# A change to a kernel

A Trainium2 kernel in Tile for eight cores. Each change is traced through the code before it is run; then its result is given, and at the end why.

## The inputs

From the reference program:

~~~python
D_MODEL = 1024
BATCH = 1
SEQ = 1024
DEPTH = 1
GRID_W = 64
N_HEADS = 8
HEAD_DIM = 64
ATTN_WIDTH = N_HEADS * HEAD_DIM
CONV_WIDTH = D_MODEL // 2
CONV_K = 3
WIN_ROWS_MAX = 8
WIN_COLS = 16
Q_COL_BLOCK = 16
KEY_COL_SPAN = 32
D_FF = 4 * D_MODEL
EPS = 1e-6
NEG_INF = -1e30
PROJ_SPLITS = [ATTN_WIDTH, ATTN_WIDTH, ATTN_WIDTH, CONV_WIDTH, CONV_WIDTH, CONV_WIDTH, D_MODEL]
PROJ_WIDTH = 3 * ATTN_WIDTH + 3 * CONV_WIDTH + 2 * D_MODEL
kernel_name = "hybrid_natten2d_shortconv_gated_encoder"
_drawn_inputs = setup_float32
def setup_float32(seed: int = 0) -> dict:
    key = jax.random.key(0)
    ks = jax.random.split(key, 16)
    f32 = jnp.float32
    def nrm(k, shape, scale):
        return jax.random.normal(k, shape, f32) * scale
    return {
        "x": nrm(ks[0], (BATCH, SEQ, D_MODEL), 1.0),
        "norm1_g": 1.0 + nrm(ks[1], (DEPTH, D_MODEL), 0.02),
        "w_in": nrm(ks[2], (DEPTH, D_MODEL, PROJ_WIDTH), D_MODEL ** -0.5),
        "q_norm_g": 1.0 + nrm(ks[3], (DEPTH, HEAD_DIM), 0.02),
        "k_norm_g": 1.0 + nrm(ks[4], (DEPTH, HEAD_DIM), 0.02),
        "rpb": nrm(ks[5], (DEPTH, N_HEADS, 2 * WIN_ROWS_MAX - 1, 2 * WIN_COLS - 1), 0.5),
        "conv_w": nrm(ks[6], (DEPTH, CONV_K, CONV_WIDTH), CONV_K ** -0.5),
        "w_attn_branch": nrm(ks[7], (DEPTH, ATTN_WIDTH, D_MODEL), ATTN_WIDTH ** -0.5),
        "w_conv_branch": nrm(ks[8], (DEPTH, CONV_WIDTH, D_MODEL), CONV_WIDTH ** -0.5),
        "w_o": nrm(ks[9], (DEPTH, D_MODEL, D_MODEL), D_MODEL ** -0.5),
        "norm2_g": 1.0 + nrm(ks[10], (DEPTH, D_MODEL), 0.02),
        "w_mlp_in": nrm(ks[11], (DEPTH, D_MODEL, D_FF), D_MODEL ** -0.5),
        "w_mlp_out": nrm(ks[12], (DEPTH, D_FF, D_MODEL), D_FF ** -0.5),
    }
def setup_float32(seed=0):
    import zlib
    import numpy as np
    out = dict(_drawn_inputs(seed))
    spreads = {}
    factors = {'norm1_g': 2.842, 'q_norm_g': 22.906, 'k_norm_g': 28.354, 'norm2_g': 12.19, 'rpb': 34.065}
    for name, (base, spread) in spreads.items():
        noise = np.random.default_rng([zlib.crc32(name.encode()), seed]).standard_normal(out[name].shape)
        drawn = base * np.exp(spread * noise) if base else spread * noise
        out[name] = __import__('jax').numpy.asarray(drawn.astype(out[name].dtype))
    for name, factor in factors.items():
        out[name] = (out[name] * factor).astype(out[name].dtype)
    return out
def setup_inputs():
    return {k: jnp.asarray(v).astype(jnp.bfloat16) for k, v in setup_float32(0).items()}
~~~

## The kernel

This version passes the check below.

~~~python
import contextlib
from concourse import bass, mybir
from concourse.libnrt import (
    PhysicalAddress,
    get_dma_mask_from_physical,
    logical_to_physical_core_id,
)
BF = mybir.dt.bfloat16
F32 = mybir.dt.float32
ALU = mybir.AluOpType
ACT = mybir.ActivationFunctionType
AX = mybir.AxisListType
PSUM = bass.MemoryType.PSUM
DRAM = bass.MemoryType.DRAM
GROUP = [list(range(8))]
ARMS = 256
EPS = 1e-6
NEG = -1e30
def input_shard_spec():
    eight = ("core_a", "core_b", "hbm")
    return {
        "x": (None, eight, None),
        "rpb": (None, eight, None, None),
        "conv_w": (None, None, eight),
        "w_mlp_in": (None, None, "hbm"),
        "w_mlp_out": (None, "hbm", None),
    }
def phys(arm, rank):
    lg = arm.logical - arm.logical % 8 + rank
    return logical_to_physical_core_id(lg, arm.node_id_4, trn_type="TRN2")
def bits(mask):
    return [e for e in range(16) if mask >> e & 1]
def kernel(tc, ins, outs):
    nc = tc.nc
    with contextlib.ExitStack() as es:
        build(tc, nc, ins, outs, es)
def build(tc, nc, ins, outs, es):
    x = ins["x"][0]
    w_in = ins["w_in"][0]
    out = outs[0][0]
    w_mi = ins["w_mlp_in"][0]
    w_mo = ins["w_mlp_out"][0]
    cst = es.enter_context(tc.tile_pool(name="cst", bufs=1))
    wts = es.enter_context(tc.tile_pool(name="wts", bufs=1))
    act = es.enter_context(tc.tile_pool(name="act", bufs=1))
    wrk = es.enter_context(tc.tile_pool(name="wrk", bufs=2))
    sml = es.enter_context(tc.tile_pool(name="sml", bufs=4))
    dram = es.enter_context(tc.tile_pool(name="scr", bufs=1, space=DRAM))
    ps = es.enter_context(tc.tile_pool(name="ps", bufs=8, space=PSUM))
    E = mybir.EngineType
    man = contextlib.ExitStack()
    man.enter_context(tc.manual_schedule(engines={E.PE, E.Activation, E.DVE, E.Pool, E.SP}))
    xall = act.tile([128, 4, 8, 256], BF, name="xall")
    msall3 = act.tile([128, 8, 2], F32, name="msall")
    msall = msall3[:, :, 0]
    rs = msall3[:, :, 1]
    oown = act.tile([128, 8, 64], BF, name="oown")
    yown = act.tile([128, 4, 128], BF, name="yown")
    npeer = act.tile([128, 8, 128], BF, name="npeer")
    prec = act.tile([128, 1024], BF, name="prec")
    chunks = ((0, 256), (256, 512), (512, 768), (768, 1024))
    gaths = []
    for i, (c0, c1) in enumerate(chunks):
        gath = act.tile([128, 8, c1 - c0], BF, name=f"gath{i}")
        gaths.append(gath)
    cc = es.enter_context(
        tc.collective(
            replica_groups=GROUP,
            shared_outs=[xall[:], msall3[:], oown[:], yown[:], npeer[:], prec[:]] + [g[:] for g in gaths],
            sems=15,
        )
    )
    xo = cst.tile([128, 1024], BF, name="xo")
    nc.sync.dma_start(xo[:, 0:512], x[:, 0:512])
    nc.scalar.dma_start(xo[:, 512:1024], x[:, 512:1024])
    pr1 = cst.tile([8, 128], BF, name="pr1")
    prm = cst.tile([24, 128], BF, name="prm")
    prq = cst.tile([2, 128], BF, name="prq")
    rp = cst.tile([15, 128], BF, name="rp")
    warm = cst.tile([128, 512], BF, name="warm")
    nc.vector.memset(warm[:], 0.0)
    nc.vector.memset(rp[:], 0.0)
    nc.vector.memset(prq[:], 0.0)
    nc.vector.memset(prm[:], 0.0)
    warm1 = cst.tile([128, 1], BF, name="warm1")
    nc.vector.memset(warm1[:], 1.0)
    onesb = cst.tile([128, 128], BF, name="onesb")
    nc.vector.memset(onesb[:], 1.0)
    onesf = cst.tile([64, 128], F32, name="onesf")
    nc.vector.memset(onesf[:], 1.0)
    mhalf = cst.tile([128, 8], F32, name="mhalf")
    nc.vector.memset(mhalf[:], -0.5)
    tiny = cst.tile([128, 1], F32, name="tiny")
    nc.vector.memset(tiny[:], 0.0)
    pid_sp = nc.sync.partition_id()
    pid_act = nc.scalar.partition_id()
    wqkv = wts.tile([128, 8, 192], BF, name="wqkv")
    wcv = wts.tile([128, 8, 192], BF, name="wcv")
    src = w_in[:, 0:3072].rearrange("(k p) (s n) -> p k s n", p=128, s=6)
    for k in range(8):
        eng = nc.scalar if k % 2 == 0 else nc.sync
        pid = pid_act if k % 2 == 0 else pid_sp
        eng.dma_start(
            wqkv[:, k, :].rearrange("p (s j) -> p s j", s=3),
            src[:, k, 0:3, bass.ds(pid * 64, 64)],
        )
    dummy = cst.tile([128, 1], F32, name="dummy")
    nc.scalar.activation(dummy[:], tiny[:], ACT.Exp)
    idf = cst.tile([128, 128], F32, name="idf")
    nc.gpsimd.memset(idf[:], 0.0)
    nc.gpsimd.affine_select(out=idf[:], in_=idf[:], compare_op=ALU.not_equal, fill=1.0, base=0, pattern=[[-1, 128]], channel_multiplier=1)
    nc.gpsimd.dma_start(pr1[:], ins["norm1_g"][0].rearrange("(k p) -> k p", p=128))
    nc.gpsimd.dma_start(rp[:, 48:79], ins["rpb"][0, 0])
    idb = cst.tile([128, 128], BF, name="idb")
    nc.vector.tensor_copy(idb[:], idf[:])
    wscr = dram.tile([15, 128], BF, name="wscr")
    def keep_warm(n):
        pw = ps.tile([128, 512], F32, name="ps")
        for _ in range(n):
            nc.tensor.matmul(pw[:], warm[:, 0:128], warm[:], start=True, stop=True)
    keep_warm(4)
    xoT = act.tile([128, 8, 128], BF, name="xoT")
    for h in range(4):
        pu = ps.tile([128, 2, 128], BF, name="ps")
        for k in range(2):
            nc.tensor.transpose(pu[:, k, :], xo[:, (h * 2 + k) * 128 : (h * 2 + k + 1) * 128], idb[:])
        nc.vector.tensor_copy(xoT[:, 2 * h : 2 * h + 2, :], pu[:])
    keep_warm(2)
    pp0 = ps.tile([128, 8], BF, name="ps")
    nc.tensor.transpose(pp0[:], pr1[:], idb[0:8, 0:8])
    keep_warm(3)
    g1 = cst.tile([128, 8], F32, name="g1")
    nc.vector.tensor_copy(g1[:], pp0[:])
    junk2 = cst.tile([128, 512], BF, name="junk2")
    ssa = cst.tile([128, 1], F32, name="ssa")
    ssb = cst.tile([128, 1], F32, name="ssb")
    msb = cst.tile([128, 1], F32, name="msb")
    mro = cst.tile([128, 2], F32, name="mro")
    rso = mro[:, 1:2]
    def gather_part(h):
        inc = cc.remote_dma_broadcast_einops(
            xall[:, h], xoT[:, h * 2 : h * 2 + 2, :].rearrange("p k n -> p (k n)"), remote_sem=cc.sems[(8, 9, 13, 14)[h]], repeat="R p f -> S p R f"
        )
        cc.wait_inc(cc.sems[(8, 9, 13, 14)[h]], inc, acquire=[xall[:, h]])
    gather_part(0)
    nc.gpsimd.dma_start(wscr[:], rp[:])
    msk = cst.tile([128, 64], F32, name="msk")
    mskb = cst.tile([128, 64], BF, name="mskb")
    nc.gpsimd.memset(msk[:], 0.0)
    gather_part(1)
    for h in (0, 64):
        nc.gpsimd.affine_select(out=msk[h : h + 64, 0:48], in_=msk[h : h + 64, 0:48], compare_op=ALU.is_ge, fill=NEG, base=8, pattern=[[1, 48]], channel_multiplier=-1)
    nc.vector.tensor_tensor_reduce(junk2[:], xo[:, 0:512], xo[:, 0:512], 1.0, 0.0, ALU.mult, ALU.add, ssb[:])
    for k in range(2):
        nc.vector.tensor_scalar(wqkv[:, k, :], wqkv[:, k, :], g1[:, k : k + 1], None, ALU.mult)
    nc.vector.tensor_tensor_reduce(junk2[:], xo[:, 512:1024], xo[:, 512:1024], 1.0, ssb[:], ALU.mult, ALU.add, ssa[:])
    nc.vector.tensor_scalar(mro[:, 0:1], ssa[:], 1.0 / 1024, EPS, ALU.mult, ALU.add)
    for k in range(2, 8):
        nc.vector.tensor_scalar(wqkv[:, k, :], wqkv[:, k, :], g1[:, k : k + 1], None, ALU.mult)
    nc.gpsimd.tensor_tensor(rso, mro[:, 0:1], mhalf[:, 0:1], ALU.pow)
    inc = cc.remote_dma_broadcast_einops(msall3[:], mro[:], remote_sem=cc.sems[10], repeat="R p f -> S p R f")
    cc.wait_inc(cc.sems[10], inc, acquire=[msall3[:]])
    gather_part(2)
    tok0 = cst.tile([128, 1], F32, name="tok0")
    sent0 = nc.gpsimd.memset(tok0[:], 0.0).ins
    nc.gpsimd.dma_start(prq[0:1, 0:64], ins["q_norm_g"][0:1])
    nc.gpsimd.dma_start(prq[1:2, 0:64], ins["k_norm_g"][0:1])
    flip = cst.tile([64, 128], BF, name="flip")
    nc.gpsimd.memset(flip[:], 0.0)
    nc.gpsimd.affine_select(out=flip[:].rearrange("p (a b) -> p a b", a=2), in_=flip[:].rearrange("p (a b) -> p a b", a=2), compare_op=ALU.not_equal, fill=1.0, base=-63, pattern=[[0, 2], [1, 64]], channel_multiplier=1)
    for h in (0, 64):
        nc.gpsimd.affine_select(out=msk[h : h + 64, 16:64], in_=msk[h : h + 64, 16:64], compare_op=ALU.is_ge, fill=NEG, base=7 - 16, pattern=[[-1, 48]], channel_multiplier=1)
    gather_part(3)
    tok1 = cst.tile([128, 1], F32, name="tok1")
    sent = nc.gpsimd.memset(tok1[:], 0.0).ins
    toep = cst.tile([64, 15, 64], BF, name="toep")
    wap = wscr[:]
    nc.gpsimd.dma_start(toep[:], bass.AP(wap.tensor, wap.offset, [[1, 64], [128, 15], [1, 64]]))
    nc.gpsimd.dma_start(prm[18:21, 0:64], ins["conv_w"][0])
    nc.gpsimd.dma_start(prm[8:16, :], ins["norm2_g"][0].rearrange("(k p) -> k p", p=128))
    loads = []
    def wload(dst, srcap, after=None):
        ins_ = nc.sync.dma_start(dst, srcap).ins
        dep = after if after is not None else (loads[-4] if len(loads) >= 4 else None)
        if dep is not None:
            tc.add_manual_dep(ins_, dep.name, mybir.DependencyInfo(mybir.DependencyClass.Sync, mybir.DependencyReason.DATA))
        loads.append(ins_)
    for k in range(8):
        wload(
            wcv[:, k, :].rearrange("p (s j) -> p s j", s=3),
            src[:, k, 3:6, bass.ds(pid_sp * 64, 64)],
            after=sent0 if k < 4 else sent,
        )
    wgt = wts.tile([128, 8, 2048], BF, name="wgt")
    gsrc = w_in[:, 3072:5120].rearrange("(k p) n -> p k n", p=128)
    wa = wts.tile([128, 4, 1024], BF, name="wa")
    wc = wts.tile([128, 4, 1024], BF, name="wc")
    wo = wts.tile([128, 8, 1024], BF, name="wo")
    wmi = wts.tile([128, 8, 2048], BF, name="wmi")
    for c in (2, 3, 0, 1):
        for h in range(2):
            f = c * 512 + h * 256
            for k in (0, 4):
                wload(wgt[:, k : k + 4, f : f + 256], gsrc[:, k : k + 4, f : f + 256])
    for dst, nm in ((wc, "w_conv_branch"), (wa, "w_attn_branch")):
        bsrc = ins[nm][0].rearrange("(k p) n -> p k n", p=128)
        for k in range(4):
            wload(dst[:, k, :], bsrc[:, k, :])
    osrc = ins["w_o"][0].rearrange("(k p) n -> p k n", p=128)
    for k in range(8):
        wload(wo[:, k, :], osrc[:, k, :])
    misrc = w_mi.rearrange("(k p) n -> p k n", p=128)
    for h in range(8):
        for k in (0, 4):
            wload(wmi[:, k : k + 4, h * 256 : h * 256 + 256], misrc[:, k : k + 4, h * 256 : h * 256 + 256])
    uT = act.tile([128, 8, 128], BF, name="uT")
    diag = cst.tile([128, 128], BF, name="diag")
    rb = cst.tile([128, 128], F32, name="rb")
    nc.vector.tensor_scalar(diag[:], idb[:], rso, None, ALU.mult)
    def row_scale():
        prb = ps.tile([128, 512], F32, name="ps")
        nc.tensor.matmul(prb[:, 0:128], onesb[:], diag[:], start=True, stop=True)
        nc.scalar.copy(rb[:], prb[:, 0:128])
        for k in range(8):
            nc.vector.scalar_tensor_tensor(uT[:, k, :], xoT[:, k, :], g1[:, k : k + 1], rb[:], ALU.mult, ALU.mult)
    pg = cst.tile([128, 24], F32, name="pg")
    g2 = pg[:, 8:16]
    cwf = pg[0:64, 18:21]
    gqk = cst.tile([64, 1], F32, name="gqk")
    grow = cst.tile([128, 64], F32, name="grow")
    def qk_gain():
        pq0 = ps.tile([128, 2], BF, name="ps")
        nc.tensor.transpose(pq0[:], prq[:], idb[0:2, 0:2])
        gg = cst.tile([128, 2], F32, name="gg")
        nc.vector.tensor_copy(gg[:], pq0[:])
        nc.vector.scalar_tensor_tensor(gqk[:], gg[0:64, 0:1], 8.0, gg[0:64, 1:2], ALU.mult, ALU.mult)
        dg = cst.tile([64, 64], F32, name="dg")
        nc.vector.tensor_scalar(dg[:], idf[0:64, 0:64], gqk[:], None, ALU.mult)
        pq1 = ps.tile([128, 512], F32, name="ps")
        nc.tensor.matmul(pq1[:, 0:64], onesf[:], dg[:], start=True, stop=True)
        nc.scalar.copy(grow[:], pq1[:, 0:64])
    def small_vectors():
        pq0 = ps.tile([128, 24], BF, name="ps")
        nc.tensor.transpose(pq0[:], prm[:], idb[0:24, 0:24])
        nc.vector.tensor_copy(pg[:], pq0[:])
    btab = cst.tile([128, 16, 64], BF, name="btab")
    bint = cst.tile([128, 9, 64], BF, name="bint")
    nc.vector.memset(bint[0:64, 8, :], NEG)
    nc.vector.memset(bint[64:128, 0, :], NEG)
    rs2 = cst.tile([128, 8], F32, name="rs2")
    nc.vector.reciprocal(rs2[:], msall)
    em = cst.tile([128, 8], F32, name="em")
    nc.vector.tensor_scalar(em[:], msall, 64 * EPS, None, ALU.mult)
    def bias_table():
        for d0, dn in ((0, 8), (8, 7)):
            pt = ps.tile([128, 8, 64], F32, name="ps")
            nc.tensor.matmul(pt[:, 0:dn, :], flip[:], toep[:, d0 : d0 + dn, :], start=True, stop=False)
            nc.tensor.matmul(pt[:, 0:dn, :], idb[:], mskb[:].unsqueeze(1).to_broadcast([128, dn, 64]), start=False, stop=True)
            for h in (0, 1):
                sl = slice(64 * h, 64 * h + 64)
                nc.scalar.copy(btab[sl, d0 + h : d0 + h + dn, :], pt[sl, 0:dn, :])
    def bias_inner():
        nc.gpsimd.tensor_copy(bint[0:64, 0:8, :], btab[0:64, 3:11, :])
        nc.gpsimd.tensor_copy(bint[64:128, 1:9, :], btab[64:128, 4:12, :])
    vt = act.tile([128, 8, 64], BF, name="vt")
    qT = act.tile([64, 1024], BF, name="qT")
    kT = act.tile([64, 1024], BF, name="kT")
    zT = act.tile([64, 1026], BF, name="zT")
    cT = act.tile([64, 1024], BF, name="cT")
    nc.vector.memset(zT[:, 0:1], 0.0)
    nc.vector.memset(zT[:, 1025:1026], 0.0)
    hold = {}
    def xs(t, k):
        return xall[:, k // 2, t, (k % 2) * 128 : (k % 2 + 1) * 128]
    def qkv(t2, h):
        if h == 0:
            hold["j", t2] = ps.tile([128, 2, 256], F32, name="ps")
        pj = hold["j", t2]
        for i in range(2):
            for k in range(2 * h, 2 * h + 2):
                nc.tensor.matmul(pj[:, i, 0:192], xs(2 * t2 + i, k), wqkv[:, k, :], start=i == 0 and k == 0, stop=i == 1 and k == 7)
    def qkv_e(t2):
        pj = hold["j", t2]
        sq = wrk.tile([128, 2, 128], F32, name="sq")
        nc.scalar.activation(sq[:], pj[:, :, 0:128], ACT.Square)
        s2 = sml.tile([128, 4], F32, name="s2")
        nc.vector.tensor_reduce(s2[:], sq[:].rearrange("p i (a b) -> p (i a) b", a=2), axis=AX.X, op=ALU.add)
        m2 = sml.tile([128, 2, 2], F32, name="m2")
        nc.vector.tensor_tensor(
            m2[:],
            s2[:].rearrange("p (i a) -> p i a", a=2),
            em[:, 2 * t2 : 2 * t2 + 2].unsqueeze(2).to_broadcast([128, 2, 2]),
            ALU.add,
        )
        r2 = sml.tile([128, 4], F32, name="r2")
        nc.gpsimd.tensor_tensor(r2[:], m2[:].rearrange("p i a -> p (i a)"), mhalf[:, 0:4], ALU.pow)
        hold["r", t2] = r2
    def qkv_v(t2):
        pj = hold["j", t2]
        for i in range(2):
            t = 2 * t2 + i
            nc.scalar.mul(vt[:, t, :], pj[:, i, 128:192], rs[:, t : t + 1])
    def qkv_e2(t2):
        pj = hold["j", t2]
        r2 = hold["r", t2]
        qk = wrk.tile([128, 2, 128], BF, name="qk", bufs=4)
        nc.vector.tensor_tensor(
            qk[:, :, 0:64],
            pj[:, :, 0:64],
            r2[:].rearrange("p (i a) -> p i a", a=2)[:, :, 0:1].to_broadcast([128, 2, 64]),
            ALU.mult,
        )
        for i in range(2):
            nc.vector.scalar_tensor_tensor(qk[:, i, 64:128], pj[:, i, 64:128], r2[:, 2 * i + 1 : 2 * i + 2], grow[:], ALU.mult, ALU.mult)
        hold["k", t2] = qk
    def qkv_t(t2):
        qk = hold["k", t2]
        ts = slice(t2 * 256, t2 * 256 + 256)
        pq = ps.tile([128, 2, 128], BF, name="ps")
        for i in range(2):
            nc.tensor.transpose(pq[:, i, :], qk[:, i, :], idb[:])
        nc.vector.tensor_copy(qT[:, ts], pq[0:64].rearrange("p a b -> p (a b)"))
        nc.vector.tensor_copy(kT[:, ts], pq[64:128].rearrange("p a b -> p (a b)"))
    def cv(t):
        pj = ps.tile([128, 512], F32, name="ps")
        for k in range(8):
            nc.tensor.matmul(pj[:, 0:192], xs(t, k), wcv[:, k, :], start=k == 0, stop=k == 7)
        hold["p", t] = pj[:, 0:192]
    def cv_pair(t2, h):
        if h == 0:
            pj = ps.tile([128, 2, 256], F32, name="ps")
            for i in range(2):
                hold["p", 2 * t2 + i] = pj[:, i, 0:192]
        for i in range(2):
            for k in range(4 * h, 4 * h + 4):
                nc.tensor.matmul(hold["p", 2 * t2 + i], xs(2 * t2 + i, k), wcv[:, k, :], start=i == 0 and k == 0, stop=i == 1 and k == 7)
    def cv_e(t):
        pj = hold["p", t]
        cm = wrk.tile([128, 64], F32, name="cm", bufs=4)
        nc.scalar.mul(cm[:], pj[:, 64:128], rs2[:, t : t + 1])
        cz = wrk.tile([128, 128], BF, name="cz", bufs=4)
        nc.scalar.mul(cz[:, 0:64], pj[:, 0:64], rs[:, t : t + 1])
        hold["c", t] = cz, cm
    def cv_z(t):
        pj = hold["p", t]
        cz, cm = hold["c", t]
        nc.vector.tensor_tensor(cz[:, 64:128], pj[:, 128:192], cm[:], ALU.mult)
    def cv_t(t):
        cz, _ = hold["c", t]
        pz = ps.tile([128, 128], BF, name="ps")
        nc.tensor.transpose(pz[:], cz[:], idb[:])
        nc.scalar.copy(cT[:, t * 128 : (t + 1) * 128], pz[0:64, :])
        nc.scalar.copy(zT[:, 1 + t * 128 : 129 + t * 128], pz[64:128, :])
    osend = act.tile([128, 8, 64], BF, name="osend")
    att = {}
    def geom(p):
        r = 2 * p
        return r, 4 <= r <= 10, min(max(r - 4, 0), 8)
    def att_s(p):
        r, inner, s = geom(p)
        n = 576 if inner else 512
        q = qT[:, p * 128 : (p + 1) * 128]
        sb = wrk.tile([128, 576], F32, name="sb")
        pa = ps.tile([128, 512], F32, name="ps")
        nc.tensor.matmul(pa[:], q, kT[:, s * 64 : s * 64 + 512], start=True, stop=True)
        mx = sml.tile([128, 1], F32, name="mx")
        if inner:
            pb = ps.tile([128, 512], F32, name="ps")
            nc.tensor.matmul(pb[:, 0:64], q, kT[:, s * 64 + 512 : s * 64 + 576], start=True, stop=True)
            bias = bint[:].rearrange("p a b -> p (a b)")
            m0 = sml.tile([128, 1], F32, name="m0")
            nc.vector.tensor_tensor_reduce(sb[:, 0:512], pa[:], bias[:, 0:512], -1.0, 3.0e38, ALU.add, ALU.min, m0[:])
            nc.vector.tensor_tensor_reduce(sb[:, 512:576], pb[:, 0:64], bias[:, 512:576], -1.0, m0[:], ALU.add, ALU.min, mx[:])
        else:
            d0 = s - r + 7
            bias = btab[:, d0 : d0 + 8, :].rearrange("p a b -> p (a b)")
            nc.vector.tensor_tensor_reduce(sb[:, 0:512], pa[:], bias, -1.0, 3.0e38, ALU.add, ALU.min, mx[:])
        att[p] = sb, mx, n
    def att_e(p):
        sb, mx, n = att[p]
        pe = wrk.tile([128, 576], BF, name="pe")
        ls = sml.tile([128, 1], F32, name="ls")
        nc.scalar.activation(pe[:, 0:n], sb[:, 0:n], ACT.Exp, bias=mx[:], scale=-1.0, accum_out=ls[:])
        att[p] = (pe, ls)
    def att_t(p):
        r, inner, s = geom(p)
        pe, ls = att[p]
        pt = ps.tile([128, 5, 128], BF, name="ps")
        pT = wrk.tile([128, 5, 128], BF, name="pT")
        for b in range(4):
            nc.tensor.transpose(pt[:, b, :], pe[:, b * 128 : (b + 1) * 128], idb[:])
        if inner:
            nc.tensor.transpose(pt[0:64, 4, :], pe[:, 512:576], idb[:])
        nc.vector.tensor_copy(pT[:, 0:4, :], pt[:, 0:4, :])
        if inner:
            nc.vector.tensor_copy(pT[0:64, 4, :], pt[0:64, 4, :])
        rl = sml.tile([128, 1], F32, name="rl")
        nc.vector.reciprocal(rl[:], ls[:])
        att[p] = (pT, rl)
    def att_o(p):
        r, inner, s = geom(p)
        pT, rl = att[p]
        po = ps.tile([128, 512], F32, name="ps")
        for b in range(4):
            nc.tensor.matmul(po[:, 0:64], pT[:, b, :], vt[:, s // 2 + b, :], start=b == 0, stop=b == 3 and not inner)
        if inner:
            nc.tensor.matmul(po[:, 0:64], pT[0:64, 4, :], vt[0:64, s // 2 + 4, :], start=False, stop=True)
        nc.scalar.mul(osend[:, p, :], po[:, 0:64], rl[:])
    gt = act.tile([128, 16, 128], BF, name="gt")
    gps = {}
    def gate(i):
        grp = (2, 3, 0, 1)[i // 4]
        j = i % 4
        if j == 0:
            gps[0] = ps.tile([128, 4, 128], F32, name="ps")
        pg_ = gps[0]
        c = (grp * 4 + j) * 128
        for k in range(8):
            nc.tensor.matmul(pg_[:, j, :], wgt[:, k, c : c + 128], uT[:, k, :], start=k == 0, stop=k == 7)
        if j == 3:
            nc.scalar.activation(gt[:, grp * 4 : grp * 4 + 4, :], pg_[:], ACT.Tanh, scale=0.5)
    ysend = act.tile([64, 8, 128], BF, name="ysend")
    yf = ysend[:].rearrange("p a b -> p (a b)")
    def conv_steps(o, e):
        n = e - o
        ca = wrk.tile([64, n], F32, name="da", bufs=1)
        cb = wrk.tile([64, n], F32, name="db", bufs=1)
        return [
            lambda: nc.vector.tensor_scalar(ca[:], zT[:, o:e], cwf[:, 0:1], None, ALU.mult),
            lambda: nc.vector.scalar_tensor_tensor(cb[:], zT[:, o + 1 : e + 1], cwf[:, 1:2], ca[:], ALU.mult, ALU.add),
            lambda: nc.vector.scalar_tensor_tensor(ca[:], zT[:, o + 2 : e + 2], cwf[:, 2:3], cb[:], ALU.mult, ALU.add),
            lambda: nc.vector.tensor_tensor(yf[:, o:e], ca[:], cT[:, o:e], ALU.mult),
        ]
    def conv_pool(o, e):
        n = e - o
        ca = wrk.tile([64, 512], F32, name="ca")
        cb = wrk.tile([64, 512], F32, name="cb", bufs=1)
        cd = wrk.tile([64, 512], F32, name="cd", bufs=1)
        nc.gpsimd.tensor_scalar(ca[:, 0:n], zT[:, o:e], cwf[:, 0:1], None, ALU.mult)
        nc.gpsimd.tensor_scalar(cb[:, 0:n], zT[:, o + 1 : e + 1], cwf[:, 1:2], None, ALU.mult)
        nc.gpsimd.tensor_scalar(cd[:, 0:n], zT[:, o + 2 : e + 2], cwf[:, 2:3], None, ALU.mult)
        nc.gpsimd.tensor_tensor(ca[:, 0:n], ca[:, 0:n], cb[:, 0:n], ALU.add)
        nc.gpsimd.tensor_tensor(cb[:, 0:n], ca[:, 0:n], cd[:, 0:n], ALU.add)
        nc.gpsimd.tensor_tensor(yf[:, o:e], cb[:, 0:n], cT[:, o:e], ALU.mult)
    def wcv_scale(ks, on_pool):
        for k in ks:
            if on_pool:
                nc.gpsimd.tensor_scalar(wcv[:, k, :], wcv[:, k, :], g1[:, k : k + 1], None, ALU.mult)
            else:
                nc.vector.tensor_scalar(wcv[:, k, :], wcv[:, k, :], g1[:, k : k + 1], None, ALU.mult)
    for t2 in range(4):
        qkv(t2, 0)
    row_scale()
    keep_warm(3)
    for t2 in range(4):
        qkv(t2, 1)
    qk_gain()
    keep_warm(2)
    for t2 in range(4):
        qkv(t2, 2)
    nc.vector.tensor_copy(mskb[:], msk[:])
    wcv_scale((0, 1, 2, 3), False)
    wcv_scale((4, 5), True)
    for t2 in range(2):
        cv_pair(t2, 0)
    for t2 in range(4):
        qkv(t2, 3)
    qkv_e(0)
    qkv_e(1)
    qkv_v(0)
    wcv_scale((6, 7), False)
    qkv_e(2)
    qkv_e(3)
    bias_table()
    for t2 in range(2):
        cv_pair(t2, 1)
    qkv_e2(0)
    qkv_v(1)
    qkv_t(0)
    qkv_e2(1)
    bias_inner()
    qkv_t(1)
    cv_e(0)
    cv_e(1)
    qkv_v(2)
    qkv_v(3)
    cv_z(0)
    cv_z(1)
    qkv_e2(2)
    gates_left = list(range(16))
    def fill(n):
        for _ in range(min(n, len(gates_left))):
            gate(gates_left.pop(0))
    def send_y():
        for arm in tc.SwitchCoreId([mybir.EngineType.Pool], n=ARMS):
            me = arm.logical % 8
            taken = 0
            transfers = []
            order = sorted(range(8), key=lambda d: len(bits(get_dma_mask_from_physical(arm.pa.phys, phys(arm, d)))))
            for d in order:
                free = bits(get_dma_mask_from_physical(arm.pa.phys, phys(arm, d)) & ~taken)[:2]
                mask = sum(1 << e for e in free)
                taken |= mask
                pa = PhysicalAddress.from_phys(phys(arm, d))
                transfers.append(
                    bass.RemoteDMATransfer(
                        dma_engine_mask=mask,
                        src=bass.Src(ysend[:, d, :]),
                        dst=bass.Dst(yown[64 * (me % 2) : 64 * (me % 2) + 64, me // 2, :], rid=pa.rid, pnc=pa.pnc, write_sem=cc.sems[0].sem),
                    )
                )
            cc.remote_dma_fused(transfers, local_sem=cc.sems[11])
        cc.wait_inc(cc.sems[0], 16, acquire=[yown[:]])
    cvs = {0: (4,), 1: (5,), 2: (6,), 3: (7,)}
    evs = {0: (2, 3), 1: (4,), 2: (5,), 3: (6,), 4: (7,)}
    fills = (0, 1, 1, 1, 2, 3, 3, 2)
    steps = []
    for p in range(8):
        att_s(p)
        if p == 0:
            qkv_e2(3)
            small_vectors()
        for t in evs.get(p, ()):
            cv_e(t)
        att_e(p)
        if p > 0:
            att_t(p - 1)
        for t in evs.get(p, ()):
            cv_z(t)
        for f in steps:
            f()
        steps = []
        if p == 5:
            send_y()
        if p < 2:
            qkv_t(p + 2)
        for t in cvs.get(p, ()):
            cv(t)
        fill(fills[p])
        if p == 0:
            cv_t(0)
            cv_t(1)
        for t in evs.get(p, ()):
            cv_t(t)
        if p == 1:
            conv_pool(0, 512)
        if p == 3:
            conv_pool(512, 768)
        if p == 4:
            steps = conv_steps(768, 1024)
        if p > 0:
            att_o(p - 1)
    fill(1)
    att_t(7)
    fill(1)
    att_o(7)
    inc = cc.remote_dma_broadcast_einops(oown[:], osend[:], remote_sem=cc.sems[1], rearrange="R P S F -> S P R F")
    cc.wait_inc(cc.sems[1], inc, acquire=[oown[:]])
    cc.wait_inc(cc.sems[11], 16, acquire_for_writing=[ysend[:]], block_collective=True)
    tok = cst.tile([128, 1], F32, name="tok")
    sent2 = nc.gpsimd.memset(tok[:], 0.0).ins
    wmo = wts.tile([128, 16, 1024], BF, name="wgt")
    mosrc = w_mo.rearrange("(k p) n -> p k n", p=128)
    for k in range(16):
        wload(wmo[:, k, :], mosrc[:, k, :], after=sent2 if k < 4 else None)
    mg = act.tile([128, 8, 128], BF, name="ysend")
    mb = []
    for g in range(2):
        pyb = ps.tile([128, 4, 128], F32, name="ps")
        for j in range(4):
            c = (g * 4 + j) * 128
            for k in range(4):
                nc.tensor.matmul(pyb[:, j, :], wc[:, k, c : c + 128], yown[:, k, :], start=k == 0, stop=k == 3)
        m = wrk.tile([128, 4, 128], F32, name="ca")
        nc.vector.scalar_tensor_tensor(m[:], gt[:, 8 + g * 4 : 12 + g * 4, :], 1.0, pyb[:], ALU.add, ALU.mult)
        mb.append(m)
    fill(16)
    oT = act.tile([128, 4, 128], BF, name="oT")
    pt = ps.tile([128, 8, 128], BF, name="ps")
    of = oown[:].rearrange("p a b -> p (a b)")
    for b in range(4):
        nc.tensor.transpose(pt[:, b, :], of[:, b * 128 : (b + 1) * 128], idb[:])
    nc.vector.tensor_copy(oT[:], pt[:, 0:4, :])
    for g in range(4):
        pya = ps.tile([128, 2, 128], F32, name="ps")
        for j in range(2):
            c = (g * 2 + j) * 128
            for k in range(4):
                nc.tensor.matmul(pya[:, j, :], wa[:, k, c : c + 128], oT[:, k, :], start=k == 0, stop=k == 3)
        ma = wrk.tile([128, 2, 128], F32, name="sq")
        nc.vector.scalar_tensor_tensor(ma[:], gt[:, g * 2 : g * 2 + 2, :], 1.0, pya[:], ALU.add, ALU.mult)
        nc.vector.tensor_tensor(mg[:, g * 2 : g * 2 + 2, :], ma[:], mb[g // 2][:, g % 2 * 2 : g % 2 * 2 + 2, :], ALU.add)
    x1 = act.tile([128, 8, 128], BF, name="qT")
    n1 = act.tile([128, 8, 128], BF, name="kT")
    sq1 = act.tile([128, 8, 128], BF, name="zT")
    def by_halves(banks, w, rhs):
        for half in range(2):
            for b, bank in enumerate(banks):
                for j in range(4):
                    c = (b * 4 + j) * 128
                    for k in range(4 * half, 4 * half + 4):
                        nc.tensor.matmul(bank[:, j, :], w[:, k, c : c + 128], rhs[:, k, :], start=j == 0 and k == 0, stop=j == 3 and k == 7)
    pos = []
    for g in range(2):
        po = ps.tile([128, 4, 128], F32, name="ps")
        pos.append(po)
    by_halves(pos, wo, mg)
    for g in range(2):
        gs = slice(g * 4, g * 4 + 4)
        nc.vector.scalar_tensor_tensor(x1[:, gs, :], pos[g][:], 0.5, xoT[:, gs, :], ALU.mult, ALU.add)
        for k in range(g * 4, g * 4 + 4):
            if k % 2:
                nc.scalar.mul(n1[:, k, :], x1[:, k, :], g2[:, k : k + 1])
            else:
                nc.vector.tensor_scalar(n1[:, k, :], x1[:, k, :], g2[:, k : k + 1], None, ALU.mult)
        nc.gpsimd.tensor_tensor(sq1[:, gs, :], x1[:, gs, :], x1[:, gs, :], ALU.mult)
    n_pair = 16
    for arm in tc.SwitchCoreId([mybir.EngineType.Pool], n=ARMS):
        me = arm.logical % 8
        pa = PhysicalAddress.from_phys(phys(arm, me ^ 1))
        mask = get_dma_mask_from_physical(arm.pa.phys, phys(arm, me ^ 1))
        assert len(bits(mask)) == n_pair
        cc.remote_dma(npeer[:], n1[:], remote_sem=cc.sems[2], pid=pa.pnc, routing_id=pa.rid, dma_engine_mask=mask)
    cc.wait_inc(cc.sems[2], n_pair, acquire=[npeer[:]])
    def relu2(ph, h, g):
        rl = wrk.tile([128, 4, 128], F32, name="sb")
        nc.vector.tensor_scalar(rl[:], ph[:], 0.0, None, ALU.max)
        nc.scalar.activation(h[:, g * 4 : g * 4 + 4, :], rl[:], ACT.Square)
    def mlp_in(n, h):
        phs = []
        for g in range(2):
            ph = ps.tile([128, 4, 128], F32, name="ps")
            phs.append(ph)
        by_halves(phs, wmi, n)
        for g in range(2):
            relu2(phs[g], h, g)
        for g in range(2, 4):
            ph = ps.tile([128, 4, 128], F32, name="ps")
            for j in range(4):
                c = (g * 4 + j) * 128
                for k in range(8):
                    nc.tensor.matmul(ph[:, j, :], wmi[:, k, c : c + 128], n[:, k, :], start=k == 0, stop=k == 7)
            relu2(ph, h, g)
    ho = wts.tile([128, 16, 128], BF, name="wa")
    hp = wts.tile([128, 16, 128], BF, name="wo")
    mlp_in(n1, ho)
    pm = ps.tile([128, 512], F32, name="ps")
    for k in range(8):
        nc.tensor.matmul(pm[:, 0:1], sq1[:, k, :], warm1[:], start=k == 0, stop=k == 7)
    msq = sml.tile([128, 1], F32, name="msq")
    nc.vector.tensor_scalar(msq[:], pm[:, 0:1], 1.0 / 1024, EPS, ALU.mult, ALU.add)
    rr = cst.tile([128, 1], F32, name="rr")
    nc.vector.reciprocal(rr[:], msq[:])
    px = ps.tile([128, 1024], BF, name="ps")
    for k in range(8):
        nc.tensor.transpose(px[:, k * 128 : (k + 1) * 128], x1[:, k, :], idb[:])
    x1t = cst.tile([128, 1024], BF, name="xo")
    nc.scalar.copy(x1t[:], px[:])
    mlp_in(npeer, hp)
    psend = act.tile([128, 1024], BF, name="cT")
    for c in range(2):
        pp = ps.tile([128, 512], F32, name="ps")
        for k in range(16):
            nc.tensor.matmul(pp[:], hp[:, k, :], wmo[:, k, c * 512 : (c + 1) * 512], start=k == 0, stop=k == 15)
        nc.scalar.copy(psend[:, c * 512 : (c + 1) * 512], pp[:])
    for arm in tc.SwitchCoreId([mybir.EngineType.Pool], n=ARMS):
        me = arm.logical % 8
        pa = PhysicalAddress.from_phys(phys(arm, me ^ 1))
        mask = get_dma_mask_from_physical(arm.pa.phys, phys(arm, me ^ 1))
        cc.remote_dma(prec[:], psend[:], remote_sem=cc.sems[3], pid=pa.pnc, routing_id=pa.rid, dma_engine_mask=mask)
    cc.wait_inc(cc.sems[3], n_pair, acquire=[prec[:]])
    rx = wts.tile([128, 1024], F32, name="wc")
    for c0, c1 in ((0, 512), (512, 1024)):
        nc.vector.scalar_tensor_tensor(rx[:, c0:c1], prec[:, c0:c1], rr[:], x1t[:, c0:c1], ALU.mult, ALU.add)
    root = pid_sp == 0
    man.close()
    es.enter_context(tc.manual_schedule(engines={E.PE, E.Activation, E.DVE, E.Pool}))
    stores = []
    for i, (c0, c1) in enumerate(chunks):
        pp = ps.tile([128, 512], F32, name="ps")
        for k in range(16):
            nc.tensor.matmul(pp[:, 0 : c1 - c0], ho[:, k, :], wmo[:, k, c0:c1], start=k == 0, stop=k == 15)
        gath = gaths[i]
        nc.vector.scalar_tensor_tensor(gath[:, 0, :], pp[:, 0 : c1 - c0], rr[:], rx[:, c0:c1], ALU.mult, ALU.add)
        sem = cc.sems[4 + i]
        for arm in tc.SwitchCoreId([mybir.EngineType.Pool], n=ARMS):
            me = arm.logical % 8
            if me:
                pa = PhysicalAddress.from_phys(phys(arm, 0))
                mask = get_dma_mask_from_physical(arm.pa.phys, phys(arm, 0))
                cc.remote_dma(gath[:, me, :], gath[:, 0, :], remote_sem=sem, pid=pa.pnc, routing_id=pa.rid, dma_engine_mask=mask, local_sem=cc.sems[12])
                if i == len(chunks) - 1:
                    cc.wait_inc(cc.sems[12], len(chunks) * len(bits(mask)), acquire_for_writing=[g[:] for g in gaths], block_collective=True)
            else:
                total = sum(len(bits(get_dma_mask_from_physical(phys(arm, r), arm.pa.phys))) for r in range(1, 8))
                cc.wait_inc(sem, total, acquire=[gath[:]])
        st = nc.sync.dma_start(out[:, c0:c1].rearrange("(r p) n -> p r n", p=128), gath[:], cond=root).ins
        for other in stores:
            tc.declare_no_dep(st, other, reason="other columns of the output")
        stores.append(st)
~~~

## The check

Each version is built for the chip and then run in the instruction-level simulator with its race detector on. The run must end, and the outputs must be finite and agree with the reference within bounds. A version can fail by a data race, a semaphore race, a deadlock, NaN or inf, wrong values, a read of memory that it has not written, or a refusal by the build. The simulator fills memory that was never written with NaN and refuses most reads of bytes that still belong to an earlier tile. Tile gives a tile its slot at its first write; tiles of one tag take their slots in the order in which the code first writes them, while other ready work may be reordered; a deadlock over slots is found when the kernel is built.

## Change 1, to the kernel above

~~~diff
--- before.py
+++ after.py
@@ -155,9 +155,12 @@
         nc.vector.tensor_scalar(wqkv[:, k, :], wqkv[:, k, :], g1[:, k : k + 1], None, ALU.mult)
     nc.vector.tensor_tensor_reduce(junk2[:], xo[:, 512:1024], xo[:, 512:1024], 1.0, ssb[:], ALU.mult, ALU.add, ssa[:])
     nc.vector.tensor_scalar(mro[:, 0:1], ssa[:], 1.0 / 1024, EPS, ALU.mult, ALU.add)
+    nc.gpsimd.tensor_tensor(rso, mro[:, 0:1], mhalf[:, 0:1], ALU.pow)
+    diag = cst.tile([128, 128], BF, name="diag")
     for k in range(2, 8):
+        if k == 6:
+            nc.vector.tensor_scalar(diag[:], idb[:], rso, None, ALU.mult)
         nc.vector.tensor_scalar(wqkv[:, k, :], wqkv[:, k, :], g1[:, k : k + 1], None, ALU.mult)
-    nc.gpsimd.tensor_tensor(rso, mro[:, 0:1], mhalf[:, 0:1], ALU.pow)
     inc = cc.remote_dma_broadcast_einops(msall3[:], mro[:], remote_sem=cc.sems[10], repeat="R p f -> S p R f")
     cc.wait_inc(cc.sems[10], inc, acquire=[msall3[:]])
     gather_part(2)
@@ -214,13 +217,12 @@
         for k in (0, 4):
             wload(wmi[:, k : k + 4, h * 256 : h * 256 + 256], misrc[:, k : k + 4, h * 256 : h * 256 + 256])
     uT = act.tile([128, 8, 128], BF, name="uT")
-    diag = cst.tile([128, 128], BF, name="diag")
     rb = cst.tile([128, 128], F32, name="rb")
-    nc.vector.tensor_scalar(diag[:], idb[:], rso, None, ALU.mult)
     def row_scale():
         prb = ps.tile([128, 512], F32, name="ps")
         nc.tensor.matmul(prb[:, 0:128], onesb[:], diag[:], start=True, stop=True)
         nc.scalar.copy(rb[:], prb[:, 0:128])
+    def own_norm():
         for k in range(8):
             nc.vector.scalar_tensor_tensor(uT[:, k, :], xoT[:, k, :], g1[:, k : k + 1], rb[:], ALU.mult, ALU.mult)
     pg = cst.tile([128, 24], F32, name="pg")
@@ -450,14 +452,13 @@
                 nc.vector.tensor_scalar(wcv[:, k, :], wcv[:, k, :], g1[:, k : k + 1], None, ALU.mult)
     for t2 in range(4):
         qkv(t2, 0)
-    row_scale()
     keep_warm(3)
     for t2 in range(4):
         qkv(t2, 1)
-    qk_gain()
-    keep_warm(2)
+    keep_warm(1)
     for t2 in range(4):
         qkv(t2, 2)
+    qk_gain()
     nc.vector.tensor_copy(mskb[:], msk[:])
     wcv_scale((0, 1, 2, 3), False)
     wcv_scale((4, 5), True)
@@ -465,6 +466,7 @@
         cv_pair(t2, 0)
     for t2 in range(4):
         qkv(t2, 3)
+    row_scale()
     qkv_e(0)
     qkv_e(1)
     qkv_v(0)
@@ -487,6 +489,7 @@
     cv_z(0)
     cv_z(1)
     qkv_e2(2)
+    own_norm()
     gates_left = list(range(16))
     def fill(n):
         for _ in range(min(n, len(gates_left))):
~~~

### Trace

1. Hunks in order.
 - Pool's `pow` into `rso` is emitted before the `for k in range(2, 8)` loop. `diag` (cst, [128,128] BF) is allocated there, and its DVE write sits at `k == 6`.
 - The old `diag` allocation and write go.
 - `row_scale` keeps the `prb` matmul (tag "ps") and the ACT copy to `rb`; its `uT` loop becomes `own_norm`.
 - `row_scale()` leaves the place after `qkv(t2, 0)`. `qk_gain()` moves after `qkv(t2, 2)`, and `keep_warm(2)` becomes `keep_warm(1)`.
 - `row_scale()` now follows `qkv(t2, 3)`.
 - `own_norm()` follows `qkv_e2(2)`.

2. Does the moved `pow` change Pool's order? Between the old and new places stand only `nc.vector.tensor_scalar` instructions. Pool still runs gather_part(1), the two affine_selects, `pow`, then the `msall3` broadcast. Its input `mro[:, 0:1]` is written by DVE one line above, and `mhalf` was memset at the start. The send of `mro` still comes after `pow`, so both columns are filled.

3. Trips of the DVE loop: k=2..5 scale `wqkv`; at k=6 `diag = idb * rso` comes first, then k=6 and k=7 are scaled. `idb` was copied before the xo transposes. `rso` is fp32 [128,1] and starts at partition 0, as does `idb`; the scalar operand is legal. The write of `rso` is on Pool and the read on DVE, a pair that Tile tracks and covers with a semaphore.

4. Can DVE, stalled at k=6, block Pool from reaching `pow`? Pool needs `mro[:, 0:1]`, emitted on DVE before the loop, plus gather parts 0 and 1. Those send `xoT` blocks written on DVE well before, on every core alike. Nothing ahead of `pow` needs wqkv blocks 6 or 7, so no cycle closes, across cores either.

5. `diag` is first read by `row_scale`'s matmul, after its write. It has its own cst tag with one allocation, merely earlier; there is no size change.

6. PSUM slots, eight of tag "ps". The four `hold["j", t2]` tiles live until `qkv_e2`. keep_warm(3) and keep_warm(1) take one tile each with no reader. `pq0` and `pq1` bring the live total to at most 6 beside the four. cv_pair(0,0) and cv_pair(1,0) add two long-lived tiles: j 4 + cv 2 = 6, leaving two slots for `pq0`, `pq1`, then `prb`.

7. Can `prb` wait for ever for a slot? `pq0` is freed by DVE's `gg` copy and `pq1` by ACT's `nc.scalar.copy(grow...)`. DVE reaches `gg` after memsets, `rs2` and `em`, which need only sems[10]. ACT's grow copy comes ahead of the rb copy. Neither needs anything later than `pq1` on PE, so `prb` gets a slot. bias_table's two `pt` tiles then reuse the two spare slots: `prb` is freed by the rb copy, which ACT runs before the Squares.

8. Is there a PE/DVE cycle around `qk_gain`? PE: qkv(.,2), transpose pq0, matmul pq1 (waits `dg`), cv_pair. DVE: gg, gqk, dg, mskb, wcv 0-3. DVE waits for pq0 only, PE for dg; cv_pair then waits for the wcv scaling. The chain runs forward. `prq` is loaded by Pool DMAs after gather_part(2), which qkv(.,2) needs anyway.

9. Accumulation: each j tile is 2×256×4 = 2048 bytes, one full bank, and each cv pair likewise. The moved `prb`, `pq0` and `pq1` starts go to other live tiles' banks. By the Trainium skill's PSUM page a first matmul clears bits only in its own bank and quadrants, so the open j groups keep their sums.

10. `grow`: ACT writes it before `qkv_e2(0)` reads it. `rb`: written after qkv(.,3), read by own_norm after `qkv_e2(2)`. ACT order is grow, rb, Square; rb waits for PE work that follows only the j groups' ends. Forward again.

11. `uT`: own_norm writes all k=0..7. Its first reader is `gate`, through `fill(fills[p])`; fills[0] is 0, so gate(0) comes at p=1, after own_norm in the code. `xoT` and `g1` have no later writer. No sml or wrk tag changes order, since neither function uses them.

12. Weighing: no fault found. The riskiest new access is DVE's early read of `rso`, closed by the `pow` line now standing before the loop. The slot squeeze at `prb` is closed by the gg and grow copies. The forecast is a pass.

Verdict before the run: it passes the check (chance of passing: 94 in 100).

### Result

The version passed the check.

## Why change 1 passed

A near version read memory that it had not written, or went out of bounds:

~~~text
concourse.bass_interp.WorkerFailure: Worker process crashed during simulation: 1 (exit code 1), 2 (exit code 1), 3 (exit code 1), 4 (exit code 1), 5 (exit code 1), 6 (exit code 1), 7 (exit code 1), 8 (exit code 1)
Worker 1 raised RuntimeError: Attempt to read data for sbuf tensor mro_214 (id: 37) accessed memory that's uninitialized
(The other workers' errors are in this exception's `raised`, and on stderr.)
~~~

From that version to this one:

~~~diff
--- before.py
+++ after.py
@@ -156,4 +156,5 @@
     nc.vector.tensor_tensor_reduce(junk2[:], xo[:, 512:1024], xo[:, 512:1024], 1.0, ssb[:], ALU.mult, ALU.add, ssa[:])
     nc.vector.tensor_scalar(mro[:, 0:1], ssa[:], 1.0 / 1024, EPS, ALU.mult, ALU.add)
+    nc.gpsimd.tensor_tensor(rso, mro[:, 0:1], mhalf[:, 0:1], ALU.pow)
     diag = cst.tile([128, 128], BF, name="diag")
     for k in range(2, 8):
@@ -161,5 +162,4 @@
             nc.vector.tensor_scalar(diag[:], idb[:], rso, None, ALU.mult)
         nc.vector.tensor_scalar(wqkv[:, k, :], wqkv[:, k, :], g1[:, k : k + 1], None, ALU.mult)
-    nc.gpsimd.tensor_tensor(rso, mro[:, 0:1], mhalf[:, 0:1], ALU.pow)
     inc = cc.remote_dma_broadcast_einops(msall3[:], mro[:], remote_sem=cc.sems[10], repeat="R p f -> S p R f")
     cc.wait_inc(cc.sems[10], inc, acquire=[msall3[:]])
~~~

The weak place is the early read of `rso`. `rso` is `mro[:, 1:2]`, and its only writer is the Pool `ALU.pow`. At `k == 6` DVE now reads it through `nc.vector.tensor_scalar(diag[:], idb[:], rso, None, ALU.mult)`.

This version holds because the `nc.gpsimd.tensor_tensor(rso, ...)` line moved up with it, ahead of the loop. The write is then traced before the read, so Tile records a dependency from Pool to DVE and generates the semaphore.

The near version differs only in that line. It left `pow` after the loop, so the `diag` multiply was traced with no earlier write to depend on. Its message names `mro_214` as uninitialized in a read; the instruction is not named, but only one read fits. `pow` reads column 0, which was written just above in both versions, and the send of `mro` follows `pow`, so the `diag` multiply's read of column 1 is the only read of `mro` ahead of its writer.

The deciding rule comes from the code order together with Tile's tracking of accesses in the order traced: the dependency that Tile records from a read to its writer can point only to a write already emitted.

The other moves keep writer before reader too: `grow` before `qkv_e2(0)`, `rb` before `own_norm()`, and `uT` before `gate`, since `own_norm()` stands ahead of the loop over `p` that first calls `fill`.

On a chip. No chip run of this version is shown, and a pass in the simulator leaves that open.

The trace in hindsight. The forecast was right, and step 3 decided it, with step 12 naming the same line: the early read of `rso` is covered by the `pow` now ahead of the loop.

Step 10 is wrong in one word, that the PE work for `rb` "follows only the j groups' ends": the calls `cv_pair(0, 0)` and `cv_pair(1, 0)` also stand ahead of `prb` on PE. They need `wcv` blocks 0 to 3, which DVE scales after `dg`, so the chain still runs forward. Step 6's "at most 6 beside the four" holds only as a total that includes the four j tiles, with `pq0` and `pq1` the other two. The other steps hold.

Recounted: a j tile is 2×256×4 = 2048 bytes, one bank; four j tiles and two cv tiles leave two of eight slots.

The pass settles for the build the slot doubts of steps 6 and 7 and the cycles of steps 4 and 8. No step rests on left-out lines.

To carry over. When a read is moved earlier in Tile code, find the line that writes those bytes and check that it is emitted before the new place, since a write traced later gives the read nothing to wait for.
